# A change to a kernel

A Trainium2 kernel in raw Bass. Each change is traced through the code before it is run; then its result is given, and at the end why.

## The inputs

From the reference program:

~~~python
D_MODEL = 1024
BATCH = 1
SEQ = 512
DEPTH = 2
CHUNK = 64
N_MIXERS = 4
HEAD_DIM = 64
ROT_DIM = HEAD_DIM // 4
ROPE_THETA = 500000.0
NORM_EPS = 1e-6
QBLK = 128
NEG_INF = -1e30
A_HEADS = D_MODEL // HEAD_DIM
A_KV_HEADS = 4
WINDOW = 128
WIN_CHUNKS = WINDOW // CHUNK
B_HEADS = D_MODEL // (2 * HEAD_DIM)
C_HEADS = D_MODEL // HEAD_DIM
C_LOOKBACK = 8
MAX_REL = 256
D_HEADS = D_MODEL // HEAD_DIM
D_KV_HEADS = 4
IDX_HEADS = 8
IDX_DIM = 64
TOPK_MAX = 256
D_FF = 2816
CONV_W = 3
A_IN = (A_HEADS + 2 * A_KV_HEADS) * HEAD_DIM
B_IN = 3 * B_HEADS * 2 * HEAD_DIM
C_IN = 3 * C_HEADS * HEAD_DIM
D_IN = (D_HEADS + 2 * D_KV_HEADS) * HEAD_DIM + IDX_HEADS * IDX_DIM + IDX_DIM + IDX_HEADS
kernel_name = 'hybrid_chunk_causal_interleaved_trunk'
_drawn_inputs = setup_inputs
def setup_inputs(seed: int = 0) -> dict:
    key = jax.random.key(seed)
    ks = iter(jax.random.split(key, 32))
    f32 = jnp.float32
    def w(shape, fan_in):
        return jax.random.normal(next(ks), shape, f32) * fan_in ** -0.5
    def gain(shape):
        return 1.0 + 0.02 * jax.random.normal(next(ks), shape, f32)
    def small(shape, sc):
        return sc * jax.random.normal(next(ks), shape, f32)
    na, nb, nc, nd = (_n_layers_of(i) for i in range(N_MIXERS))
    x = jax.random.normal(next(ks), (BATCH, SEQ, D_MODEL), f32)
    offset = jax.random.randint(next(ks), (BATCH, 1), 0, 4096, dtype=jnp.int32)
    positions = (offset + jnp.arange(SEQ, dtype=jnp.int32)[None, :]).astype(jnp.int32)
    return {
        'x': x,
        'positions': positions,
        'attn_norm': gain((DEPTH, D_MODEL)),
        'ffn_norm': gain((DEPTH, D_MODEL)),
        'ffn_w_up': w((DEPTH, D_MODEL, 2 * D_FF), D_MODEL),
        'ffn_conv_w': w((DEPTH, CONV_W, D_FF), CONV_W),
        'ffn_conv_b': small((DEPTH, D_FF), 0.02),
        'ffn_w_down': w((DEPTH, D_FF, D_MODEL), D_FF),
        'a_w_in': w((na, D_MODEL, A_IN), D_MODEL),
        'a_sinks': small((na, A_HEADS), 0.5),
        'a_w_out': w((na, A_HEADS * HEAD_DIM, D_MODEL), A_HEADS * HEAD_DIM),
        'b_w_in': w((nb, D_MODEL, B_IN), D_MODEL),
        'b_lam_q1': small((nb, HEAD_DIM), 0.1),
        'b_lam_k1': small((nb, HEAD_DIM), 0.1),
        'b_lam_q2': small((nb, HEAD_DIM), 0.1),
        'b_lam_k2': small((nb, HEAD_DIM), 0.1),
        'b_subln': gain((nb, 2 * HEAD_DIM)),
        'b_w_out': w((nb, B_HEADS * 2 * HEAD_DIM, D_MODEL), B_HEADS * 2 * HEAD_DIM),
        'c_w_in': w((nc, D_MODEL, C_IN), D_MODEL),
        'c_rel_bias': small((nc, C_HEADS, 2 * MAX_REL + 1), 0.1),
        'c_w_out': w((nc, C_HEADS * HEAD_DIM, D_MODEL), C_HEADS * HEAD_DIM),
        'd_w_in': w((nd, D_MODEL, D_IN), D_MODEL),
        'd_idx_knorm': gain((nd, IDX_DIM)),
        'd_w_out': w((nd, D_HEADS * HEAD_DIM, D_MODEL), D_HEADS * HEAD_DIM),
        'final_norm': gain((D_MODEL,)),
    }
def setup_inputs(seed=0):
    import zlib
    import numpy as np
    out = dict(_drawn_inputs(seed))
    spreads = {}
    factors = {'attn_norm': 2.726,
     'ffn_conv_b': 3.625,
     'a_sinks': 64.0,
     'b_lam_q2': 190.151,
     'b_subln': 49.122,
     'final_norm': 23.215}
    for name, (base, spread) in spreads.items():
        noise = np.random.default_rng([zlib.crc32(name.encode()), seed]).standard_normal(out[name].shape)
        drawn = base * np.exp(spread * noise) if base else spread * noise
        out[name] = __import__('jax').numpy.asarray(drawn.astype(out[name].dtype))
    for name, factor in factors.items():
        out[name] = (out[name] * factor).astype(out[name].dtype)
    return out
~~~

## The kernel

This version passes the check below. Parts that the changes do not touch are left out, as marked.

~~~python
from contextlib import ExitStack
from itertools import chain
import math
import concourse.bass as bass
from concourse import mybir
P = 128
T = 512
NT = T // P
D = 1024
KC = D // P
HD = 64
UW = 384
# ... lines 13 to 18 left out
THETA, ROT = 500000.0, HD // 4
HALF = ROT // 2
LAMBDA_INIT = 0.8 - 0.6 * math.exp(-0.3 * 1)
TWO_PI_PARTS = (6.28125, 0.0019350051879882812, 3.019916050561733e-07)
# ... lines 23 to 28 stand in the diff
for _name, _n, _cols, _dmas, _cut in (
        ("attnA", UA, KC * UW, 3, 4), ("outA", OB, KC * ODC * P, 1, 4),
        ("up0", FB, KC * 2 * P, 2, 1), ("down0", FB, D, 1, 2),
        ("attnB", UB, KC * UW, 3, 4), ("outB", OB, KC * ODC * P, 1, 4),
        ("up1", FB, KC * 2 * P, 2, 1), ("down1", FB, D, 1, 2)):
    PHASES[_name] = (_first, _n, _cols, _dmas, _landed, _cut, _parts)
    _first += _n
    _landed += 16 * _dmas * (_n // 2)
    _parts += _cut * _n
ORDER = list(PHASES)
# ... lines 39 to 45 stand in the diff
F32 = mybir.dt.float32
F32R = mybir.dt.float32r
BF16 = mybir.dt.bfloat16
I32 = mybir.dt.int32
class Chain:
    def __init__(self, eng, sem):
        self.eng, self.sem, self.base, self.k = eng, sem, 0, 0
# ... lines 53 to 59 left out
    def enter(self, r, per, at=0):
        self.start, self.per = self.base + self.k - per * at, per
# ... lines 62 to 65 left out
def trunk(nc, x, positions, attn_norm, ffn_norm, ffn_w_up, ffn_conv_w, ffn_conv_b, ffn_w_down,
# ... lines 67 to 69 left out
    with ctx:
        def sb(name, shape, dt=F32, stack=ctx):
            return stack.enter_context(nc.sbuf_tensor(name, shape, dt))
        def sem(name):
            return ctx.enter_context(nc.semaphore(name))
        xT = sb("xT", [P, KC, T])
        h_hi = sb("h_hi", [P, KC, T], F32R)
        h_lo = sb("h_lo", [P, KC, T], F32R)
        raw = sb("raw", [P, 2, KC * UW])
        w_hi = sb("w_hi", [P, 2, KC * UW], F32R)
        w_lo = sb("w_lo", [P, 2, KC * UW], F32R)
# ... lines 81 to 84 left out
        ident = sb("ident", [P, P])
# ... lines 86 to 89 left out
        vecT = sb("vecT", [P, 2, R_ALL])
# ... lines 91 to 104 left out
        with ExitStack() as st:
            ot_hi = sb("ot_hi", [P, KC, T], F32R, st)
            ot_lo = sb("ot_lo", [P, KC, T], F32R, st)
            qk = sb("qk", [P, NT, UW], F32, st)
# ... lines 109 to 123 left out
        with ExitStack() as st:
            x_tok = sb("x_tok", [P, NT, D], F32, st)
            grow = sb("grow", [KC, P], F32, st)
            vrow = sb("vrow", [P, 2, P], F32, st)
            pos_i = sb("pos_i", [NT, P], I32, st)
            pos_f = sb("pos_f", [NT, P], F32, st)
            posT = sb("posT", [P, NT], F32, st)
# ... lines 131 to 139 left out
        ps = ctx.enter_context(nc.psum_tensor("ps", [P, 8, T], F32))
# ... lines 141 to 145 left out
        x_landed = [sem(f"x_landed{t}") for t in range(NT)]
# ... lines 147 to 151 left out
        hi_done = sem("hi_done")
        lo_done = sem("lo_done")
# ... lines 154 to 156 left out
        posT_tr = sem("posT_tr")
        posT_done = sem("posT_done")
        ang_done = sem("ang_done")
        trig_done = sem("trig_done")
        vecT_tr = sem("vecT_tr")
# ... lines 162 to 167 stand in the diff
        sq_done = sem("sq_done")
        ss_done = sem("ss_done")
        ms_done = sem("ms_done")
        ln_done = sem("ln_done")
        rstd_done = sem("rstd_done")
        hhi_done = sem("hhi_done")
        hlo_done = sem("hlo_done")
        proj_done = sem("proj_done")
# ... lines 176 to 207 left out
        y_act = sem("y_act")
        y_dve = sem("y_dve")
        gain_landed = sem("gain_landed")
# ... lines 211 to 216 stand in the diff
            return t if isinstance(u, int) and u == 0 else PJ[t % 2]
        def values(kind, dst, s, t, bank):
            src = ps[:, bank, 2 * P:UW]
# ... lines 220 to 230 left out
        def outputs_a(dst, u, t, e):
            rows = slice(e * HD, (e + 1) * HD)
# ... lines 233 to 241 left out
        def cols(ph):
            return PHASES[ph][2]
        def parts(ph):
            return PHASES[ph][5]
        def part_done(ph, i, c=None):
            n = parts(ph)
            return i * n + (PHASES[ph][6] + (n if c is None else c + 1))
# ... lines 249 to 251 left out
        NORM = {"A": 0, "F0": 1, "B": 2, "F1": 3, "end": 4}
        PHASE = {"A": "attnA", "B": "attnB"}
# ... lines 254 to 259 left out
        def wait_used(eng, ph, i):
            l = layer(ph)
            if ph[:4] == "attn":
                eng.wait_ge(proj_done, i * NT + (NT * (UNIT0[ph[4]] + 1)))
# ... lines 264 to 272 left out
        def _(sp):
            xv = x.rearrange("b (t p) d -> p (b t) d", p=P)
            sp.dma_start(pos_i[:, :], positions.rearrange("b (t p) -> (b t) p", p=P))\
# ... lines 276 to 282 stand in the diff
                wv = w[0].rearrange("(k p) n -> p k n", p=P)
                rv = raw[:, s, :].rearrange("p (k n) -> p k n", k=KC)
                sp.dma_start(rv[:, chunks, 0:qw], wv[:, chunks, bass.ds(i * qw, qw)]).then_inc(signal, 16)
                for side in range(2):
                    at = qw + side * kvw
                    sp.dma_start(rv[:, chunks, at:at + kvw],
                                 wv[:, chunks, bass.ds(i * kvw + (D if side == 0 else v_at(ph)), kvw)])\
                      .then_inc(signal, 16)
            def load(ph, s, turn, wait):
                i = 2 * turn + s
                if wait == "own":
                    sp.wait_ge(lo_done, part_done(ph, i - 2))
                elif wait == "before":
                    q = ORDER[ORDER.index(ph) - 1]
                    sp.wait_ge(lo_done, part_done(q, n_blocks(q) - 2 + s))
                if ph[:4] == "attn":
                    load_attn(ph, s, i, slice(0, KC), raw_landed[s])
                elif ph[:3] == "out":
                    w = a_w_out if ph == "outA" else b_w_out
                    wv = w[0].rearrange("(k p) n -> p k n", p=P)
                    rv = raw[:, s, 0:cols(ph)].rearrange("p (k n) -> p k n", k=KC)
                    sp.dma_start(rv, wv[:, :, bass.ds(i * ODC * P, ODC * P)])\
                      .then_inc(raw_landed[s], 16)
                elif ph[:2] == "up":
                    wv = ffn_w_up[int(ph[2])].rearrange("(k p) n -> p k n", p=P)
                    rv = raw[:, s, 0:cols(ph)].rearrange("p (k g n) -> p k g n", k=KC, g=2)
                    for g in range(2):
                        sp.dma_start(rv[:, :, g, :], wv[:, :, bass.ds(i * P + g * F, P)])\
                          .then_inc(raw_landed[s], 16)
                else:
                    wv = ffn_w_down[int(ph[4])].rearrange("(f p) n -> p f n", p=P)
                    sp.dma_start(raw[:, s, 0:D], wv[:, bass.ds(i, 1), :])\
                      .then_inc(raw_landed[s], 16)
            def v_at(ph):
                return D + 256 if ph == "attnA" else 2 * D
            def vectors(l):
                n = CONVW * FB
                sp.dma_start(vrow[R_CONVW:R_CONVW + n, l, :],
                             ffn_conv_w[l].rearrange("c (f p) -> (c f) p", p=P)).then_inc(vec_landed, 16)
                sp.dma_start(vrow[R_CONVB:R_CONVB + FB, l, :],
                             ffn_conv_b[l].rearrange("(f p) -> f p", p=P)).then_inc(vec_landed, 16)
                sp.dma_start(vrow[R_ATTN:R_ATTN + KC, l, :],
                             attn_norm[l].rearrange("(f p) -> f p", p=P)).then_inc(vec_landed, 16)
                sp.dma_start(vrow[R_FFN:R_FFN + KC, l, :],
# ... lines 327 to 332 stand in the diff
            sp.dma_start(vrow[R_FINAL:R_FINAL + KC, 1, :],
                         final_norm.rearrange("(f p) -> f p", p=P)).then_inc(vec_landed, 16)
            sp.dma_start(vrow[R_SUBLN:R_SUBLN + 1, 1, :], b_subln).then_inc(vec_landed, 16)
            sp.dma_start(sink_in[:, :], a_sinks.partition_broadcast(P)).then_inc(sink_landed, 16)
            for i, v in enumerate((b_lam_q1, b_lam_k1, b_lam_q2, b_lam_k2)):
                sp.dma_start(lam[:, i, :], v.partition_broadcast(P)).then_inc(lam_landed, 16)
            for ph in ORDER:
# ... lines 340 to 345 left out
                else:
                    with sp.Fori(1, n_blocks(ph) // 2) as r:
# ... lines 348 to 351 left out
            for b in range(2 * NT):
                sp.wait_ge(y_dve if b % 2 else y_act, b // 2 + 1)
                at = slice(b // NT * half, (b // NT + 1) * half)
                sp.dma_start(ov[:, b % NT, at], x_tok[:, b % NT, at]).then_inc(stored, 16)
            sp.wait_ge(stored, 16 * 2 * NT)
        @block.gpsimd
        def _(pool):
            pool.memset(ident[:, :], 0.0).then_inc(const_done, 1)
            pool.wait_ge(const_done, 1)
            pool.affine_select(out=ident[:, :], in_=ident[:, :], compare_op=ALU.not_equal, fill=1.0,
# ... lines 362 to 369 left out
            for row in (0, HD):
                pool.memset(mask_q[row:row + 1, 0:HD], 1.0).then_inc(const_done, 1)
                pool.memset(mask_q[row + 32:row + 33, HD:P], 1.0).then_inc(const_done, 1)
                pool.memset(mask_k[row:row + 1, 0:HD], NEG).then_inc(const_done, 1)
# ... lines 374 to 388 stand in the diff
                pe.matmul(out_, a_lo, b_hi, start=start, stop=False)
                pe.matmul(out_, a_hi, b_lo, start=False, stop=False)
# ... lines 391 to 408 stand in the diff
                pe.transpose(ps[:, TB, 0:R_FINAL], vrow[0:R_FINAL, 0, :], ident[0:R_FINAL, 0:R_FINAL])
                pe.transpose(ps[:, TB, P:P + R_ALL], vrow[0:R_ALL, 1, :],
                             ident[0:R_ALL, 0:R_ALL]).then_inc(vecT_tr, 1)
# ... lines 412 to 421 left out
            def projection(kind, u, s, tiles):
                ph = PHASE[kind]
                wh = w_hi[:, s, :].rearrange("p (k n) -> p k n", k=KC)
                wl = w_lo[:, s, :].rearrange("p (k n) -> p k n", k=KC)
                tile0 = NT * (u + UNIT0[kind])
# ... lines 427 to 433 stand in the diff
                    tok = slice(t * P, (t + 1) * P)
                    if kc == 0 and not first_unit:
                        unit1 = isinstance(u, int) and u == 1 and t < 2
# ... lines 437 to 443 stand in the diff
                                        start=(kc == 0 and m == 0), stop=(kc == KC - 1 and m == 2))
                        n += 1
                        if kc == KC - 1 and m == 2:
# ... lines 447 to 452 stand in the diff
            def transposes(bank, blocks, inputs):
                for (c, i) in zip(blocks, inputs):
                    ins = pe.transpose(ps[:, bank, c * P:(c + 1) * P], i, ident[:, :])
                return ins
            def fill_qk(kind, u, c):
# ... lines 458 to 460 left out
                        pe.wait_ge(oln_done, u - 1)
                if not (isinstance(u, int) and u == 0):
                    pe.wait_ge(tlo_done, fill_no(kind, u, c) - 1)
# ... lines 464 to 471 stand in the diff
                slabs = projection(kind, 1, 1, (0, 1))
                if kind == "A":
                    run(slabs, 3)
                    little_vectors()
                    run(slabs, 3)
                    pe.wait_ge(vecT_done, 2)
                else:
                    run(slabs, 6)
                for c in range(QFILLS[kind]):
                    fill_qk(kind, 0, c)
                run(slabs, 3)
# ... lines 483 to 485 left out
                run(slabs, 24)
            def scores_a(u, t):
# ... lines 488 to 490 left out
                    pe.wait_ge(plo_done, tile_no("A", u, t - 2))
                q = slice(t * P, (t + 1) * P)
                lo = 0 if t else P
                keys = slice((t - 1) * P if t else 0, (t + 1) * P)
                for e in range(2):
                    rows = slice(e * HD, (e + 1) * HD)
# ... lines 497 to 506 left out
                pe.wait_ge(p_done, tile_no("A", u, t))
# ... lines 508 to 512 left out
            def values_a(u, t):
                pe.wait_ge(plo_done, tile_no("A", u, t))
# ... lines 515 to 518 left out
                for kt in (0, 1) if t else (1,):
                    v = t - 1 + kt
                    ins = hi_lo(ps[:, OBK, :], v_hi[:, u % 2, v, :], v_lo[:, u % 2, v, :],
# ... lines 522 to 524 left out
            def unit_a(u):
                more = u + 1 < UA
                if u + 2 < UA:
                    ahead = projection("A", u + 2, u % 2, (0, 1))
                elif more:
                    ahead = out_ahead(0, (0, 1), range(4))
                else:
                    ahead = chain(out_ahead(0, (2,), range(6)), out_ahead(0, (0, 1), range(4, 6)),
                                  out_ahead(0, (3,), range(6)))
                slabs = chain(projection("A", u + 1, (u + 1) % 2, (2, 3)) if more else (), ahead)
# ... lines 535 to 603 left out
            def unit_b(u, s, more=True, more2=True):
# ... lines 605 to 611 left out
                slabs = chain(projection("B", u + 1, 1 - s, (2, 3)) if more else (), ahead)
# ... lines 613 to 641 left out
            def out_products(l, dc, chunks):
                ph, s = ("outA", "outB")[l], dc // ODC % 2
                wh = w_hi[:, s, 0:cols(ph)].rearrange("p (k n) -> p k n", k=KC)
                wl = w_lo[:, s, 0:cols(ph)].rearrange("p (k n) -> p k n", k=KC)
# ... lines 646 to 651 left out
            def out_ahead(l, dcs, chunks):
                ph = ("outA", "outB")[l]
                for kc in chunks:
                    for dc in dcs:
                        pe.wait_ge(lo_done, part_done(ph, dc // ODC, kc * parts(ph) // KC))
# ... lines 657 to 667 left out
            def out_projection(l):
                pe.wait_ge(olo_done, NT * UA + UB * l)
                norm = NORM["F0"] if l == 0 else NORM["F1"]
                for dc in range(KC):
                    if dc >= 4:
                        pe.wait_ge(x_ready, KC * norm + dc - 3)
                    ahead = OUT_AHEAD[l] if dc < 4 else 0
                    ph = ("outA", "outB")[l]
                    for c in range(parts(ph)):
                        n = KC // parts(ph)
                        rows = range(max(ahead, c * n), (c + 1) * n)
                        if rows:
                            pe.wait_ge(lo_done, part_done(ph, dc // ODC, c))
# ... lines 681 to 685 left out
            def up_pair(l, r, is_first):
                ph, norm = f"up{l}", NORM["F0"] if l == 0 else NORM["F1"]
                for s in range(2):
                    pe.wait_ge(lo_done, part_done(ph, r * 2 + s))
                    if not is_first:
                        pe.wait_ge(u_done, r * 2 + (FB * l + s - 1))
                    wh = w_hi[:, s, 0:cols(ph)].rearrange("p (k g n) -> p k g n", k=KC, g=2)
                    wl = w_lo[:, s, 0:cols(ph)].rearrange("p (k g n) -> p k g n", k=KC, g=2)
                    if is_first:
                        pe.wait_ge(x_ready, KC * norm + (6 if s == 0 else KC))
# ... lines 696 to 698 left out
                    for g, kc in order:
                        if is_first and s == 0 and g == 0:
                            pe.wait_ge(hlo_done, KC * norm + kc + 1)
# ... lines 702 to 707 left out
            def down_pair(l, r, is_first, is_last):
# ... lines 709 to 716 left out
                for s, dc in order:
                    part = dc * parts(ph) // KC
                    if (s, part) not in begun:
                        pe.wait_ge(lo_done, part_done(ph, r * 2 + s, part))
# ... lines 721 to 753 left out
            def back(dc, tiles):
                for t in tiles:
                    at = slice(dc % 4 * P, (dc % 4 + 1) * P)
# ... lines 757 to 760 left out
            pe.wait_ge(x_ready, KC * NORM["end"] + 4)
# ... lines 762 to 764 left out
            pe.wait_ge(x_ready, KC * NORM["end"] + 7)
# ... lines 766 to 771 left out
            pe.wait_ge(ln_done, NORM["end"] + 1)
# ... lines 773 to 775 left out
        def _(act):
            def high(ph, s, turn, used=None, c=0, wait=None):
                if c >= parts(ph):
                    return
                n = cols(ph) // parts(ph)
                at = slice(c * n, (c + 1) * n)
                if used is not None and c == 0:
                    wait_used(act, *used)
                if c == 0 if wait is None else wait:
                    act.wait_ge(raw_landed[s], landed(ph, s, turn) if isinstance(turn, int)
                                else turn * (16 * PHASES[ph][3]) + landed(ph, s, 0))
                act.activation(w_hi[:, s, at], raw[:, s, at], ACT.Copy).then_inc(hi_done, 1)
            def high_after(ph, b, c=0):
                if b + 2 < n_blocks(ph):
                    high(ph, b % 2, b // 2 + 1, (ph, b), c)
                elif ph != ORDER[-1]:
                    high(ORDER[ORDER.index(ph) + 1], b % 2, 0, (ph, b), c)
# ... lines 793 to 795 left out
            def gained(norm, dc, gain):
                act.wait_ge(x_ready, KC * norm + dc + 1)
                dst, done = (y_feat, y_done) if norm == NORM["end"] else (h_hi, hhi_done)
                act.activation(dst[:, dc, :], xT[:, dc, :], ACT.Copy, scale=gain).then_inc(done, 1)
            def square(norm, dc):
                if KC * (norm - 1) + dc >= 2:
                    act.wait_ge(ss_done, KC * (norm - 1) + dc - 1)
                act.activation(sq[:, dc % 2, :], xT[:, dc, :], ACT.Square).then_inc(sq_done, 1)
            def rsqrt(norm, dst, src, scale=1.0):
                if norm != NORM["A"]:
                    act.wait_ge(ms_done, norm)
                act.activation(dst, src, ACT.Ln, bias=eps[:, :], scale=scale).then_inc(ln_done, 1)
                act.wait_ge(ln_done, norm + 1)
                act.activation(dst, dst, ACT.Exp, scale=-0.5).then_inc(rstd_done, 1)
            def take(kind, u, s, t):
                n = u * NT + (NT * UNIT0[kind] + t)
                if isinstance(u, int) and u == 0 and t == 0:
                    act.wait_ge(rstd_done, NORM[kind] + 1)
                act.wait_ge(proj_done, n + 1)
                b = pj(u, t)
                bank, scale = ps[:, b, :], rstd_tok[:, t:t + 1]
                if kind == "A":
                    act.activation(qk[:, t, 5 * HD:6 * HD], bank[:, 4 * HD:5 * HD], ACT.Copy, scale=scale)
                    act.activation(qk[:, t, 0:5 * HD], bank[:, 0:5 * HD], ACT.Copy, scale=scale)
                else:
                    act.activation(qk[:, t, 0:2 * P], bank[:, 0:2 * P], ACT.Copy, scale=scale)
                dst, src = values(kind, v_hi, s, t, b)
                act.activation(dst, src, ACT.Copy, scale=scale).then_inc(proj_out, 1)
            def high_qk(kind, u, c):
                act.wait_ge(tr_done, fill_no(kind, u, c))
                act.activation(qt_hi[:, c, :], ps[:, qk_bank(u, c), :], ACT.Copy).then_inc(thi_done, 1)
            def high_p(kind, u, t):
                act.wait_ge(ptr_done, tile_no(kind, u, t))
                act.activation(*probs(kind, pt_hi, t), ACT.Copy).then_inc(phi_done, 1)
            def exps_a(u, t):
# ... lines 831 to 833 left out
                for h in range(4):
                    s = ps[:, s_bank(t) + h // 2, (h % 2) * 256 + lo:(h % 2 + 1) * 256]
                    ins = act.activation(prob[:, t % 2, h * 256 + lo:(h + 1) * 256], s, ACT.Exp,
                                         bias=nb[:, t, h:h + 1], scale=SCALE,
                                         accum_out=rowsum[:, t, h:h + 1])
                ins.then_inc(exp_done, 1)
            def exps_b(u, t):
                n = (t + 1) * P
                act.wait_ge(nb_done, u * NT + (NT * UNIT0["B"] + t + 1))
                for e in range(2):
                    ins = act.activation(prob[:, t % 2, e * T:e * T + n], ps[:, s_bank(t) + e, 0:n],
                                         ACT.Exp, bias=nb[:, t, e:e + 1], scale=SCALE,
# ... lines 846 to 850 left out
            act.activation(sin16[:, :, 0:HALF], ang[:, :, :], ACT.Sin, scale=-1.0)
            act.activation(sin16[:, :, HALF:ROT], ang[:, :, :], ACT.Sin).then_inc(trig_done, 1)
            act.preload_act_table_set("natural_log_exp_and_others")
            def square_tokens(t):
                act.wait_ge(x_landed[t], 16)
                if t:
# ... lines 857 to 880 stand in the diff
                exps(0, 0)
                take(kind, 1, 1, 0)
                if kind == "A":
                    act.wait_ge(lam_sum, 1)
                    act.activation(lam_s[:, 2:4], lam_s[:, 0:2], ACT.Exp).then_inc(lam_exp, 1)
            def high_out_a(u, t):
                act.wait_ge(pv_done, NT * u + t + 1)
                for e in range(2):
                    dst, src = outputs_a(ot_hi, u, t, e)
                    ins = act.activation(dst, src, ACT.Copy)
                ins.then_inc(ohi_done, 1)
            def weights(u, c):
                if u < UA - 1:
                    high_after("attnA", u, c)
            first_scores("A", exps_a)
            for u in range(UA):
# ... lines 897 to 899 left out
                if more:
                    take("A", u + 1, (u + 1) % 2, 1)
# ... lines 902 to 905 left out
                if more:
                    take("A", u + 1, (u + 1) % 2, 2)
                weights(u, 2)
                exps_a(u, 2)
                if more:
                    take("A", u + 1, (u + 1) % 2, 3)
# ... lines 912 to 921 left out
                if u == UA - 2:
                    high_whole("attnA", UA - 1)
                high_out_a(u, 2)
                high_p("A", u, 3)
                if more2:
                    take("A", u + 2, u % 2, 0)
# ... lines 928 to 930 left out
            def after_out(l):
                ph, norm = ("outA", "outB")[l], NORM["F0"] if l == 0 else NORM["F1"]
                for b in range(OB):
                    for e in range(ODC):
                        dc = ODC * b + e
                        gained(norm, dc, vecT[:, l, R_FFN + dc:R_FFN + dc + 1])
# ... lines 937 to 940 left out
            def high_u(l, s, f):
                act.wait_ge(u_done, f + (FB * l + 1))
                act.activation(u_hi[:, s, :], u_all[:, bass.ds(f, 1), :], ACT.Copy).then_inc(uhi_done, 1)
# ... lines 944 to 979 left out
            def rsqrt_head(u):
# ... lines 981 to 984 left out
                act.activation(rstd[:, :], rstd[:, :], ACT.Exp, scale=-0.5).then_inc(orstd_done, 1)
            def high_out_b(u):
                act.wait_ge(otmp_done, u + 1)
                act.activation(ot_hi[:, bass.ds(u, 1), :], htmp[:, 0, :], ACT.Copy).then_inc(ohi_done, 1)
# ... lines 989 to 1044 left out
            act.wait_ge(rstd_done, NORM["end"] + 1)
            for b in range(0, 2 * NT, 2):
                act.wait_ge(y_tr, b + 1)
                act.activation(x_tok[:, b % NT, b // NT * (D // 2):(b // NT + 1) * (D // 2)], ps[:, b, :],
                               ACT.Copy, scale=rstd_tok[:, b % NT:b % NT + 1]).then_inc(y_act, 1)
        @block.vector
        def _(dve):
            own = Chain(dve, dve_self)
            def low_w(ph, s, i, c=0):
                if c >= parts(ph):
                    return
                n = cols(ph) // parts(ph)
                at = slice(c * n, (c + 1) * n)
                dve.wait_ge(hi_done, part_done(ph, i, c))
                dve.tensor_tensor(w_lo[:, s, at], raw[:, s, at], w_hi[:, s, at].bitcast(F32),
                                  ALU.subtract).then_inc(lo_done, 1)
# ... lines 1061 to 1078 left out
            def low_h(norm, kc, gain):
                dve.wait_ge(hhi_done, KC * norm + kc + 1)
                dve.scalar_tensor_tensor(out=h_lo[:, kc, :], in0=xT[:, kc, :], scalar=gain,
                                         in1=h_hi[:, kc, :].bitcast(F32), op0=ALU.mult,
                                         op1=ALU.subtract).then_inc(hlo_done, 1)
            def rope(kind, u):
# ... lines 1085 to 1089 left out
                lo, hi = slice(0, HALF), slice(HALF, ROT)
                dve.wait_ge(proj_out, u * NT + (NT * (UNIT0[kind] + 1)))
                own.mark(dve.tensor_tensor(a, x_[:, :, :, 0:ROT], c.broadcast_to((P, NT, nh, ROT)), ALU.mult))
                own.mark(dve.tensor_tensor(b[:, :, :, lo], x_[:, :, :, hi],
                                           s[:, :, :, lo].broadcast_to((P, NT, nh, HALF)), ALU.mult))
                own.link(dve.tensor_tensor(b[:, :, :, hi], x_[:, :, :, lo],
                                           s[:, :, :, hi].broadcast_to((P, NT, nh, HALF)), ALU.mult))
                dve.tensor_tensor(x_[:, :, :, 0:ROT], a, b, ALU.add).then_inc(rope_done, 1)
            def low_v(kind, u, s, t):
# ... lines 1099 to 1101 left out
                dve.scalar_tensor_tensor(out=dst, in0=src, scalar=rstd_tok[:, t:t + 1],
                                         in1=values(kind, v_hi, s, t, b)[0].bitcast(F32), op0=ALU.mult,
                                         op1=ALU.subtract).then_inc(vlo_done, 1)
            def low_qk(kind, u, c):
                dve.wait_ge(thi_done, fill_no(kind, u, c))
                dve.tensor_tensor(qt_lo[:, c, :], ps[:, qk_bank(u, c), :], qt_hi[:, c, :].bitcast(F32),
                                  ALU.subtract).then_inc(tlo_done, 1)
            def low_p(kind, u, t):
                dve.wait_ge(phi_done, tile_no(kind, u, t))
                dst, src = probs(kind, pt_lo, t)
                dve.tensor_tensor(dst, src, probs(kind, pt_hi, t)[0].bitcast(F32), ALU.subtract)\
                   .then_inc(plo_done, 1)
            def maxima_a(u, t):
# ... lines 1115 to 1119 left out
                own.link(dve.scalar_tensor_tensor(out=nb[:, t, :], in0=den[:, t, :], scalar=SCALE,
                                                  in1=sink, op0=ALU.mult, op1=ALU.min))
                dve.tensor_tensor(sd[:, t, :], nb[:, t, :], sink, ALU.subtract).then_inc(nb_done, 1)
            def divide_a(u, t):
# ... lines 1124 to 1129 left out
                dve.tensor_tensor(p, p, r, ALU.mult).then_inc(p_done, 1)
            def maxima_b(u, t):
# ... lines 1132 to 1135 left out
                dve.tensor_scalar(nb[:, t, 0:2], den[:, t, 0:2], SCALE, None, ALU.mult)\
                   .then_inc(nb_done, 1)
            def combine_b(u, t):
# ... lines 1139 to 1141 left out
                own.link(dve.tensor_scalar(rden[:, t, 2:3], rden[:, t, 1:2], neglam[:, :], None, ALU.mult))
                p0, p1 = prob[:, t % 2, 0:n], prob[:, t % 2, T:T + n]
                own.link(dve.tensor_scalar(p1, p1, rden[:, t, 2:3], None, ALU.mult))
                dve.scalar_tensor_tensor(out=p0, in0=p0, scalar=rden[:, t, 0:1], in1=p1, op0=ALU.mult,
                                         op1=ALU.add).then_inc(p_done, 1)
# ... lines 1147 to 1153 stand in the diff
                                       invf[:, :].unsqueeze(1).broadcast_to((P, NT, HALF)), ALU.mult))
            own.link(dve.tensor_scalar(turns[:, :, :], ang[:, :, :], 1.0 / (2 * math.pi), ROUND,
                                       ALU.mult, ALU.add))
            own.link(dve.tensor_scalar(turns[:, :, :], turns[:, :, :], ROUND, None, ALU.subtract))
            for part in TWO_PI_PARTS:
                own.link(dve.scalar_tensor_tensor(out=ang[:, :, :], in0=turns[:, :, :], scalar=-part,
                                                  in1=ang[:, :, :], op0=ALU.mult, op1=ALU.add))
            own.link(dve.tensor_scalar(ang[:, :, :], ang[:, :, :], PI_BELOW, -PI_BELOW, ALU.min, ALU.max))
            own.link(dve.tensor_scalar(angneg[:, :, :], ang[:, :, :], -1.0, None, ALU.mult))
            own.link(dve.tensor_tensor(angneg[:, :, :], ang[:, :, :], angneg[:, :, :], ALU.max))
# ... lines 1164 to 1177 stand in the diff
                dve.tensor_copy(vecT[:, 0, R_FFN:R_FINAL], ps[:, TB, R_FFN:R_FINAL]).then_inc(vecT_done, 1)
                dve.tensor_copy(vecT[:, 1, :], ps[:, TB, P:P + R_ALL]).then_inc(vecT_done, 1)
                dve.wait_ge(sink_landed, 16)
                own.link(dve.tensor_scalar(nsink[:, :].rearrange("p (u e c) -> p u e c", u=UA, e=2),
                                           sink_in[:, :].rearrange("p (u c e) -> p u e c", u=UA, e=2),
                                           -1.0, None, ALU.mult))
            def lambda_sums():
                dve.wait_ge(lam_landed, 64)
                for i in range(2):
                    ins = dve.tensor_tensor_reduce(lam[:, 2 * i, :], lam[:, 2 * i, :], lam[:, 2 * i + 1, :],
                                                   1.0, 0.0, ALU.mult, ALU.add, lam_s[:, i:i + 1])
# ... lines 1189 to 1191 left out
            def lambda_of_sums():
                dve.wait_ge(lam_exp, 1)
                own.link(dve.tensor_tensor(neglam[:, :], lam_s[:, 3:4], lam_s[:, 2:3], ALU.subtract))
                own.link(dve.tensor_scalar(neglam[:, :], neglam[:, :], LAMBDA_INIT, None, ALU.subtract))
                own.link(dve.tensor_scalar(gainB[:, :], vecT[:, 1, R_SUBLN:R_SUBLN + 1], 1.0 - LAMBDA_INIT,
                                           None, ALU.mult))
# ... lines 1198 to 1207 stand in the diff
                maxima(0, 0)
                maxima(0, 1)
                if kind == "A":
                    lambda_sums()
# ... lines 1212 to 1215 left out
            def low_out_a(u, t):
                dve.wait_ge(ohi_done, NT * u + t + 1)
                for e in range(2):
                    dst, src = outputs_a(ot_lo, u, t, e)
                    ins = dve.tensor_tensor(dst, src, outputs_a(ot_hi, u, t, e)[0].bitcast(F32),
                                            ALU.subtract)
                    if e == 0:
                        own.mark(ins)
                ins.then_inc(olo_done, 1)
            def weights_a(u, c):
# ... lines 1226 to 1232 stand in the diff
                divide_a(u, 1)
                if more:
                    low_v("A", u + 1, (u + 1) % 2, 1)
# ... lines 1236 to 1258 left out
                if u == UA - 2:
                    low_whole("attnA", UA - 1)
# ... lines 1261 to 1271 left out
            def add_to_stream(norm, done, n, banks, gain, weights):
                late = KC + 1 if norm == NORM["B"] else 2 if gain else 1
                for dc in range(KC + late):
                    if dc < KC:
                        dve.wait_ge(done, n + dc + 1)
                        dve.tensor_tensor(xT[:, dc, :], xT[:, dc, :], ps[:, banks[dc % len(banks)], :],
                                          ALU.add).then_inc(x_ready, 1)
                    if gain and 1 <= dc <= KC:
                        low_h(norm, dc - 1, vecT[:, gain[0], gain[1] + dc - 1:gain[1] + dc])
# ... lines 1281 to 1283 left out
            def after_out(l):
# ... lines 1285 to 1288 left out
                add_to_stream(NORM["F0"] if l == 0 else NORM["F1"], oproj_done, KC * l, OUT_BANKS[l],
                              (l, R_FFN), weights)
            def low_u(l, s, f):
                dve.wait_ge(uhi_done, f + (FB * l + 1))
                dve.tensor_tensor(u_lo[:, s, :], u_all[:, bass.ds(f, 1), :].rearrange("p a b -> p (a b)"),
                                  u_hi[:, s, :].bitcast(F32), ALU.subtract).then_inc(ulo_done, 1)
            def gate(l, s, f):
                def w(row):
                    return vecT[:, l, bass.ds(f + row, 1)]
# ... lines 1298 to 1303 left out
                dve.scalar_tensor_tensor(out=c[:, 2:], in0=a[:, 0:T - 2], scalar=w(R_CONVW),
                                         in1=c[:, 2:], op0=ALU.mult, op1=ALU.add).then_inc(conv_done, 1)
# ... lines 1306 to 1308 left out
                dve.tensor_tensor(u_all[:, bass.ds(f, 1), :].rearrange("p a b -> p (a b)"), gated[:, s, :],
                                  a, ALU.mult).then_inc(u_done, 1)
            def feed_forward(l):
                up, down = f"up{l}", f"down{l}"
                dve.wait_ge(rstd_done, (NORM["F0"] if l == 0 else NORM["F1"]) + 1)
# ... lines 1314 to 1338 left out
            def norm_head(u):
                dve.wait_ge(orstd_done, u + 1)
                dve.scalar_tensor_tensor(out=htmp[:, 0, :], in0=ps[:, OBK, :], scalar=gainB[:, :],
                                         in1=rstd[:, :], op0=ALU.mult, op1=ALU.mult).then_inc(otmp_done, 1)
            def low_out_b(u):
                dve.wait_ge(ohi_done, u + (NT * UA + 1))
                dve.tensor_tensor(ot_lo[:, bass.ds(u, 1), :].rearrange("p a b -> p (a b)"), htmp[:, 0, :],
                                  ot_hi[:, bass.ds(u, 1), :].rearrange("p a b -> p (a b)").bitcast(F32),
                                  ALU.subtract).then_inc(olo_done, 1)
# ... lines 1348 to 1407 left out
            dve.wait_ge(rstd_done, NORM["end"] + 1)
            for b in range(1, 2 * NT, 2):
                dve.wait_ge(y_tr, b + 1)
                dve.tensor_scalar(x_tok[:, b % NT, b // NT * (D // 2):(b // NT + 1) * (D // 2)], ps[:, b, :],
                                  rstd_tok[:, b % NT:b % NT + 1], None, ALU.mult).then_inc(y_dve, 1)
# ... lines 1413 to 1434 left out
~~~

## The check

Each version is built for the chip and then run in the instruction-level simulator with its race detector on. The run must end, and the outputs must be finite and agree with the reference within bounds. A version can fail by a data race, a semaphore race, a deadlock, NaN or inf, wrong values, a read of memory that it has not written, or a refusal by the build. The simulator fills memory that was never written with NaN and refuses most reads of bytes that still belong to an earlier tile. The race detector takes semaphore waits and drains, with what follows from them, as order. Queue order serves between TensorE's matmuls and transposes, except in the row-tile case below; on another engine it does not order a compute instruction's write after an earlier compute instruction's read, whatever the distance. It also counts as data races, when nothing orders them, two engines on one PSUM bank and 32-partition quadrant, reads included; two matmuls from different row tiles of one tiling mode into one bank and quadrant; and two Pool instructions in which different Q7 cores both read or both write the same 16 partitions, the cores being counted from each operand's start partition. A wait on an engine's compute instruction covers its earlier compute instructions. Most reads of SBUF or PSUM bytes last written under another tensor's name are refused, padding included.

## Change 1, to the kernel above

~~~diff
--- before.py
+++ after.py
@@ -23,6 +23,7 @@
 ROUND = 12582912.0
 PI_BELOW = 3.1415925
 UA, UB = 4, 8
+FIRST_BACK = 3
 OB, ODC = 4, 2
 PHASES = {}
 _first = _landed = _parts = 0
@@ -39,7 +40,6 @@
 PER_UNIT_B = 3 + 4 * 4
 R_CONVW, R_CONVB, R_ATTN, R_FFN, R_FINAL, R_SUBLN, R_ALL = 0, 66, 88, 96, 104, 112, 113
 CONSTS = 1 + HALF + 4 + 10
-FIRST_LOWS = 2
 ALU = mybir.AluOpType
 ACT = mybir.ActivationFunctionType
 AX = mybir.AxisListType
@@ -162,6 +162,10 @@
         vecT_done = sem("vecT_done")
         lam_sum = sem("lam_sum")
         lam_exp = sem("lam_exp")
+        x_tr0 = sem("x_tr0")
+        x_ready0 = sem("x_ready0")
+        hhi_done0 = sem("hhi_done0")
+        hlo_done0 = sem("hlo_done0")
         x_tr = sem("x_tr")
         x_sq = sem("x_sq")
         x_ready = sem("x_ready")
@@ -211,6 +215,12 @@
         half_landed = sem("half_landed")
         stored = sem("stored")
         dve_self = sem("dve_self")
+        def first_x(kc, t=None):
+            if t is None:
+                return ps[:, 4 + kc // 2, (kc % 2) * 2 * P:(kc % 2 + 1) * 2 * P]
+            return ps[:, 4 + kc // 2, (kc % 2 * 2 + t % 2) * P:(kc % 2 * 2 + t % 2 + 1) * P]
+        def pair_cols(pair):
+            return slice(pair * 2 * P, (pair + 1) * 2 * P)
         def qk_bank(u, c):
             return (TB, 2, 3)[c] if isinstance(u, int) and u == 0 else TB
         def pj(u, t):
@@ -276,7 +286,7 @@
               .then_inc(pos_landed, 16)
             sp.dma_start(grow[:, :], attn_norm[0].rearrange("(k p) -> k p", p=P))\
               .then_inc(gain_landed, 16)
-            for t in range(NT):
+            for t in range(2):
                 sp.dma_start(x_tok[:, t, :], xv[:, t, :]).then_inc(x_landed[t], 16)
             def load_attn(ph, s, i, chunks, signal):
                 w, qw, kvw = (a_w_in, 256, 64) if ph == "attnA" else (b_w_in, P, P)
@@ -327,6 +337,8 @@
                              ffn_norm[l].rearrange("(f p) -> f p", p=P)).then_inc(vec_landed, 16)
             load_attn("attnA", 0, 0, slice(0, KC // 2), half_landed)
             load_attn("attnA", 0, 0, slice(KC // 2, KC), raw_landed[0])
+            for t in range(2, NT):
+                sp.dma_start(x_tok[:, t, :], xv[:, t, :]).then_inc(x_landed[t], 16)
             load("attnA", 1, 0, None)
             vectors(0)
             vectors(1)
@@ -374,15 +386,6 @@
                 pool.memset(mask_k[row:row + 1, 3 * HD:4 * HD], NEG).then_inc(const_done, 1)
                 pool.memset(mask_k[row + 32:row + 33, 0:2 * HD], NEG).then_inc(const_done, 1)
             pool.wait_ge(const_done, CONSTS)
-            def low(ph, s, i):
-                n = cols(ph) // parts(ph)
-                for c in range(parts(ph)):
-                    at = slice(c * n, (c + 1) * n)
-                    pool.wait_ge(hi_done, part_done(ph, i, c))
-                    pool.tensor_tensor(w_lo[:, s, at], raw[:, s, at], w_hi[:, s, at].bitcast(F32),
-                                       ALU.subtract).then_inc(lo_done, 1)
-            for i in range(FIRST_LOWS):
-                low("attnA", i, i)
         @block.tensor
         def _(pe):
             def hi_lo(out_, a_hi, a_lo, b_hi, b_lo, start, stop):
@@ -391,18 +394,15 @@
                 return pe.matmul(out_, a_hi, b_hi, start=False, stop=stop)
             pe.wait_ge(ident_done, 1)
             pe.wait_ge(pos_done, 1)
-            pe.transpose(ps[:, 7, 0:NT], pos_f[:, :], ident[0:NT, 0:NT]).then_inc(posT_tr, 1)
+            pe.transpose(ps[:, 0, 0:NT], pos_f[:, :], ident[0:NT, 0:NT]).then_inc(posT_tr, 1)
             pe.wait_ge(gain_landed, 16)
-            pe.transpose(ps[:, 6, 0:KC], grow[:, :], ident[0:KC, 0:KC]).then_inc(posT_tr, 1)
-            for t in range(NT):
+            pe.transpose(ps[:, 1, 0:KC], grow[:, :], ident[0:KC, 0:KC]).then_inc(posT_tr, 1)
+            for t in range(2):
                 pe.wait_ge(x_landed[t], 16)
                 for kc in range(KC):
-                    if t == 0 and kc == 6:
-                        pe.wait_ge(posT_done, 2)
-                    ins = pe.transpose(ps[:, kc, t * P:(t + 1) * P], x_tok[:, t, kc * P:(kc + 1) * P],
-                                       ident[:, :])
-                    if t == NT - 1:
-                        ins.then_inc(x_tr, 1)
+                    ins = pe.transpose(first_x(kc, t), x_tok[:, t, kc * P:(kc + 1) * P], ident[:, :])
+                    if t == 1:
+                        ins.then_inc(x_tr0, 1)
             pe.wait_ge(const_done, CONSTS)
             def little_vectors():
                 pe.wait_ge(vec_landed, 16 * 10)
@@ -427,7 +427,7 @@
                 coming = tiles[0] == 0
                 first_unit = isinstance(u, int) and u == 0
                 order = [(t, kc) for t in tiles for kc in range(KC)]
-                if coming and first_unit:
+                if first_unit and (coming or kind == "A"):
                     order.sort(key=lambda x: x[1])
                 n = 0
                 for t, kc in order:
@@ -437,7 +437,7 @@
                         pe.wait_ge(vlo_done, tile0 + (t - NT + 1 if unit1 else t - 1))
                     if t == 0 and kc % 2 == 0:
                         pe.wait_ge(lo_done, part_done(ph, u, kc // 2))
-                    if first_unit and t == 0:
+                    if first_unit and t == (2 if kind == "A" else 0):
                         pe.wait_ge(hlo_done, KC * NORM[kind] + kc + 1)
                     for m, (a, b) in enumerate(((h_lo, wh), (h_hi, wl), (h_hi, wh))):
                         ins = pe.matmul(ps[:, pj(u, t), 0:UW], a[:, kc, tok], b[:, kc, :],
@@ -447,6 +447,30 @@
                             ins.then_inc(proj_done, 1)
                         if n % 4 == 0:
                             yield
+            def first_pair():
+                wh = w_hi[:, 0, :].rearrange("p (k n) -> p k n", k=KC)
+                wl = w_lo[:, 0, :].rearrange("p (k n) -> p k n", k=KC)
+                pe.wait_ge(posT_done, 2)
+                for kc in range(KC):
+                    if kc % 2 == 0:
+                        pe.wait_ge(lo_done, part_done("attnA", 0, kc // 2))
+                    pe.wait_ge(hlo_done0, kc + 1)
+                    for t in range(2):
+                        tok = slice(t * P, (t + 1) * P)
+                        ins = hi_lo(ps[:, t, 0:UW], h_hi[:, kc, tok], h_lo[:, kc, tok],
+                                    wh[:, kc, :], wl[:, kc, :], start=(kc == 0), stop=(kc == KC - 1))
+                        if kc == KC - 1:
+                            ins.then_inc(proj_done, 1)
+                    if kc >= FIRST_BACK:
+                        for t in range(2, NT):
+                            pe.wait_ge(x_landed[t], 16)
+                        for k in (2 * (kc - FIRST_BACK), 2 * (kc - FIRST_BACK) + 1):
+                            if k >= KC:
+                                continue
+                            pe.wait_ge(x_ready0, k + 1)
+                            for t in range(2, NT):
+                                ins = pe.transpose(first_x(k, t), x_tok[:, t, k * P:(k + 1) * P], ident[:, :])
+                            ins.then_inc(x_tr, 1)
             def run(slabs, k):
                 for _ in range(k):
                     next(slabs, None)
@@ -464,8 +488,13 @@
                 transposes(qk_bank(u, c), range(NT), [qk[:, t, c * P:(c + 1) * P] for t in range(NT)])\
                     .then_inc(tr_done, 1)
             def start_unit0(kind):
-                slabs = chain(projection(kind, 0, 0, (0, 1)), projection(kind, 0, 0, (2, 3)))
-                run(slabs, 12 + 8)
+                if kind == "A":
+                    first_pair()
+                    slabs = projection(kind, 0, 0, (2, 3))
+                    run(slabs, 8)
+                else:
+                    slabs = chain(projection(kind, 0, 0, (0, 1)), projection(kind, 0, 0, (2, 3)))
+                    run(slabs, 12 + 8)
                 if kind == "B":
                     mean_square_tok(NORM["B"])
                 run(slabs, 4)
@@ -857,24 +886,34 @@
                     act.wait_ge(x_sq, t)
                 act.activation(sq[:, :, :].rearrange("p a b -> p (a b)"), x_tok[:, t, :], ACT.Square,
                                accum_out=x_ss[:, t:t + 1]).then_inc(x_sq, 1)
+            def gained0(pair, kc):
+                act.wait_ge(x_ready if pair else x_ready0, kc + 1)
+                at = pair_cols(pair)
+                act.activation(h_hi[:, kc, at], xT[:, kc, at], ACT.Copy,
+                               scale=vecT[:, 0, R_ATTN + kc:R_ATTN + kc + 1])\
+                   .then_inc(hhi_done if pair else hhi_done0, 1)
+            def high0(c):
+                if c == 0:
+                    act.wait_ge(half_landed, 16 * 3)
+                high("attnA", 0, 0, None, c, wait=(c == 2))
             square_tokens(0)
-            square_tokens(1)
             for kc in range(KC):
-                gained(NORM["A"], kc, vecT[:, 0, R_ATTN + kc:R_ATTN + kc + 1])
-                if kc == 0:
-                    act.wait_ge(half_landed, 16 * 3)
-                if kc < 4:
-                    high("attnA", 0, 0, None, kc, wait=(kc == 2))
-            square_tokens(2)
-            square_tokens(3)
+                gained0(0, kc)
+                if kc % 2 == 0:
+                    high0(kc // 2)
+            for t in range(1, NT):
+                square_tokens(t)
             act.wait_ge(const_done, CONSTS)
             act.wait_ge(x_sq, NT)
             rsqrt(NORM["A"], rstd_tok[:, :], x_ss[:, :], 1.0 / D)
-            high("attnA", 1, 0, None, 0)
-            for t in range(NT):
+            for kc in range(KC):
+                gained0(1, kc)
+                if kc % 4 == 3:
+                    take("A", 0, 0, kc // 4)
+            for t in range(2, NT):
+                high("attnA", 1, 0, None, 2 * (t - 2))
+                high("attnA", 1, 0, None, 2 * (t - 2) + 1, wait=False)
                 take("A", 0, 0, t)
-                if t < NT - 1:
-                    high("attnA", 1, 0, None, t + 1)
             def first_scores(kind, exps):
                 for c in range(QFILLS[kind]):
                     high_qk(kind, 0, c)
@@ -1147,7 +1186,7 @@
             dve.wait_ge(pos_landed, 16)
             dve.tensor_copy(pos_f[:, :], pos_i[:, :]).then_inc(pos_done, 1)
             dve.wait_ge(posT_tr, 1)
-            dve.tensor_copy(posT[:, :], ps[:, 7, 0:NT]).then_inc(posT_done, 1)
+            dve.tensor_copy(posT[:, :], ps[:, 0, 0:NT]).then_inc(posT_done, 1)
             dve.wait_ge(posT_done, 1)
             dve.wait_ge(const_done, 1 + HALF)
             own.link(dve.tensor_tensor(ang[:, :, :], posT[:, :].unsqueeze(2).broadcast_to((P, NT, HALF)),
@@ -1164,14 +1203,32 @@
             dve.tensor_scalar(angcos[:, :, :], angneg[:, :, :], -1.0, math.pi / 2, ALU.mult, ALU.add)\
                .then_inc(ang_done, 1)
             dve.wait_ge(posT_tr, 2)
-            dve.tensor_copy(vecT[:, 0, R_ATTN:R_ATTN + KC], ps[:, 6, 0:KC]).then_inc(posT_done, 1)
+            dve.tensor_copy(vecT[:, 0, R_ATTN:R_ATTN + KC], ps[:, 1, 0:KC]).then_inc(posT_done, 1)
             dve.wait_ge(posT_done, 2)
-            for kc in range(KC + 2):
-                if kc < KC:
-                    dve.wait_ge(x_tr, kc + 1)
-                    dve.tensor_copy(xT[:, kc, :], ps[:, kc, :]).then_inc(x_ready, 1)
-                if kc >= 2:
-                    low_h(NORM["A"], kc - 2, vecT[:, 0, R_ATTN + kc - 2:R_ATTN + kc - 1])
+            def copy_x(pair, kc):
+                dve.wait_ge(x_tr if pair else x_tr0, kc + 1)
+                dve.tensor_copy(xT[:, kc, pair_cols(pair)], first_x(kc)).then_inc(x_ready if pair else x_ready0, 1)
+            def low_h0(pair, kc):
+                dve.wait_ge(hhi_done if pair else hhi_done0, kc + 1)
+                at = pair_cols(pair)
+                dve.scalar_tensor_tensor(out=h_lo[:, kc, at], in0=xT[:, kc, at],
+                                         scalar=vecT[:, 0, R_ATTN + kc:R_ATTN + kc + 1],
+                                         in1=h_hi[:, kc, at].bitcast(F32), op0=ALU.mult,
+                                         op1=ALU.subtract).then_inc(hlo_done if pair else hlo_done0, 1)
+            copy_x(0, 0)
+            copy_x(0, 1)
+            for kc in range(KC):
+                if kc % 2 == 0:
+                    low_w("attnA", 0, 0, kc // 2)
+                low_h0(0, kc)
+                if kc + 2 < KC:
+                    copy_x(0, kc + 2)
+            copy_x(1, 0)
+            copy_x(1, 1)
+            for kc in range(KC):
+                low_h0(1, kc)
+                if kc + 2 < KC:
+                    copy_x(1, kc + 2)
             def little_vectors():
                 dve.wait_ge(vecT_tr, 1)
                 dve.tensor_copy(vecT[:, 0, 0:R_ATTN], ps[:, TB, 0:R_ATTN])
@@ -1198,10 +1255,14 @@
             def first_scores(kind, maxima, divide):
                 for t in range(NT):
                     low_v(kind, 0, 0, t)
+                    if kind == "A" and t >= 2:
+                        low_w("attnA", 1, 1, t - 2)
                 if kind == "A":
                     dve.wait_ge(trig_done, 1)
                 rope(kind, 0)
                 if kind == "A":
+                    for c in range(2, 4):
+                        low_w("attnA", 1, 1, c)
                     little_vectors()
                 for c in range(QFILLS[kind]):
                     low_qk(kind, 0, c)
@@ -1226,7 +1287,6 @@
                 if u < UA - 1:
                     low_after("attnA", u, c)
             first_scores("A", maxima_a, divide_a)
-            dve.wait_ge(lo_done, part_done("attnA", FIRST_LOWS - 1))
             for u in range(UA):
                 more, more2 = u + 1 < UA, u + 2 < UA
                 low_p("A", u, 0)
~~~

### Trace

1. The hunks, in order.
 - `FIRST_BACK = 3` is added and `FIRST_LOWS` is removed.
 - Four semaphores are added: `x_tr0`, `x_ready0`, `hhi_done0`, `hlo_done0`.
 - `first_x` maps chunk kc to half of PSUM bank 4 + kc//2. `pair_cols` picks 256 columns of xT.
 - SP loads x tiles 0 and 1 first, and tiles 2 and 3 after the first attnA weights.
 - Pool loses its `low` loop on w_lo.
 - PE puts the position and gain transposes in banks 0 and 1, and x tiles 0 and 1 in banks 4 to 7.
 - The projection ordering and the `hlo_done` wait move to tile 2 for kind A.
 - `first_pair` is new, and `start_unit0` calls it.
 - ACT gets `gained0` and `high0`, and its takes are reordered.
 - DVE reads banks 0 and 1, and gets `copy_x`, `low_h0` and extra `low_w` calls. The wait on `lo_done` before the unit loop goes.

2. SP order. Do the late x loads stall anything? Tiles 2 and 3 are issued with no wait ahead of them, before `load("attnA", 1, 0, None)`. PE waits `x_landed[2]` and `x_landed[3]` at 16 from kc=3 on, and ACT's `square_tokens(t)` waits for its own tile. Each x tile has its own semaphore, so no wait can be met by a different transfer.

3. Weight splitting. The removed Pool loop waited on `hi_done` per part and incremented `lo_done` four times for each of blocks 0 and 1. DVE now calls `low_w("attnA", 0, 0, c)` at kc = 0, 2, 4, 6, then `low_w("attnA", 1, 1, c)` for c = 0, 1 after `low_v` of tiles 2 and 3, then c = 2, 3 after rope. The total is again 8, all from one engine in order. ACT supplies `hi_done` parts 1 to 4 through `high0(kc // 2)` and parts 5 to 8 around `take` 2 and 3. The removed wait on `lo_done` ordered Pool against DVE; DVE now makes those increments itself. This closes.

4. Small transposes. `posT` is read from bank 0 and the gain from bank 1. PE writes bank 1 while DVE may read bank 0, which are different banks. `first_pair` waits `posT_done` 2 before its matmuls on banks 0 and 1, so DVE has finished both reads. The gain copy is also the source of the `vecT` scale; ACT's `x_ready0` wait covers that earlier DVE write.

5. First pair, placement of the writes. The PE loop is `for t in range(2)`, then `for kc in range(KC)`, writing `first_x(kc, t)`. For t=1:
 - kc=0: bank 4 + 0 = 4, columns (0·2+1)·128 = 128:256, then x_tr0 = 1.
 - kc=1: bank 4 + 0 = 4, columns (1·2+1)·128 = 384:512, then x_tr0 = 2.
 - kc=2: bank 5, columns 128:256, x_tr0 = 3.
 - kc=7: bank 7, columns 384:512, x_tr0 = 8.
Two consecutive chunks share a bank, whereas the old code gave each kc a bank of its own.

6. Suspicion: can DVE read bank 4 for chunk 0 while PE still writes bank 4 for chunk 1? The reader is `dve.wait_ge(x_tr if pair else x_tr0, kc + 1)` and then `tensor_copy(xT[:, kc, pair_cols(pair)], first_x(kc))`. For copy_x(0, 0) the wait is x_tr0 >= 1, met by the kc=0 transpose. The operand is bank 4, columns 0:256, all 128 partitions. The kc=1, t=1 transpose is PE's very next instruction, with no wait between, and writes bank 4, columns 384:512, on the same four quadrants.

7. Does any other edge order that pair? DVE's earlier waits are `posT_tr` 1 and 2, `const_done` and its own semaphores; all the PE increments among them precede the x transposes. On the PE side, nothing between kc=0 and kc=1 waits on DVE, since the next waits are `const_done` and then `posT_done` 2. So the write at kc=1 is neither before nor after the read. The columns are disjoint, but the Trainium skill's PSUM page says that TensorE writing and VectorE reading one bank and quadrant collide even at disjoint columns, and the check counts this as a race. The same holds for chunks 2/3 in bank 5, 4/5 in bank 6 and 6/7 in bank 7, except where DVE happens to run late.

8. Second pair, writes onto banks that DVE may still be reading from the first. At kc=3 PE has passed hlo_done0 >= 4. DVE's order is copy 0, copy 1, low_h0 0, copy 2, low_h0 1, copy 3, low_h0 2, copy 4, low_h0 3. Thus copies 0 to 4 are complete and bank 4 is free. At kc=4, hlo_done0 >= 5 covers copy 5, so bank 5 is free. At kc=6, hlo_done0 >= 7 covers copy 7, so bank 7 is free. At kc=7, k is 8 and 9 and is skipped. These writes are ordered.

9. Second pair, DVE's reads. For k=0 PE transposes tiles 2 and 3 into bank 4, columns 0:256, and raises x_tr to 1. It then waits `x_ready0 >= 2`, long met, and writes k=1 into bank 4, columns 256:512. DVE's copy_x(1, 0) waits only x_tr >= 1. Before it stands low_h0(0, 7), which needs `hhi_done0` 8 from ACT, and ACT's chain needs x_ready0 and weights, nothing from PE's k=1. The same unordered bank sharing appears a second time.

10. Remaining places. On ACT, takes 0 and 1 come after gained0(1, 3) and gained0(1, 7), which need x_ready 4 and 8. PE gets `x_tr` to 8 during kc=6 and needs only pair-0 lows and lo_done 4, none of which waits for a take. No cycle appears. xT halves are written and read under the same tensor name, and x_ready and hlo_done still end at 8. `transpose` output is fp32 in PSUM, `tensor_copy` reads PSUM on VectorE, and both are legal.

11. Weighing. The counts and cycles close, and no operand looks illegal. The first thing met is the read of bank 4 by copy_x(0, 0) against PE's kc=1 transpose of tile 1, with no edge in either direction under any schedule; step 9 repeats it later. The forecast is a data race as a PSUM bank conflict between TensorE and VectorE.

Verdict before the run: it fails with a data race (chance of passing: 6 in 100).

### Result

The version failed with a data race.

~~~text
PsumBankConflict: PSUM bank conflict (core 0): DVE READ(ps) and the earlier PE WRITE(ps) both use PSUM bank 4, partitions 0-31, and nothing orders them: the earlier instruction is PE instruction #12 and engine DVE is only synchronized with PE instructions through #11.
Prior Instruction I-407 :  PE Matmult out=[dt.float32@ps_set+2432:[[4096, 128], [1, 128]]] in=[dt.float32@ident_set:[[128, 128], [1, 128]], dt.float32@x_tok_set+1152:[[4096, 128], [1, 128]]] start_tensor_calc=True stop_tensor_calc=True is_transpose=True tile_size=(128, 128) tile_position=(0, 0)  update:S[x_tr0]++1
Current Instruction I-5272 : DVE TensorCopy wait:S[x_tr0]>=1 out=[dt.float32@xT_set:[[4096, 128], [1, 256]]] in=[dt.float32@ps_set+2048:[[4096, 128], [1, 256]]]  update:S[x_ready0]++1
~~~

## Trying a fix

Steps 6 and 7 found it. PE #12 (I-407, offset 2432, columns 384:512 of bank 4) is chunk 1 of tile 1; the DVE read I-5272 of bank 4 waits only x_tr0>=1, PE #11. Both pairs need the bank's second chunk, per step 9.

~~~diff
--- before.py
+++ after.py
@@ -1207,5 +1207,5 @@
             dve.wait_ge(posT_done, 2)
             def copy_x(pair, kc):
-                dve.wait_ge(x_tr if pair else x_tr0, kc + 1)
+                dve.wait_ge(x_tr if pair else x_tr0, kc // 2 * 2 + 2)
                 dve.tensor_copy(xT[:, kc, pair_cols(pair)], first_x(kc)).then_inc(x_ready if pair else x_ready0, 1)
             def low_h0(pair, kc):
~~~

Each copy now waits for counts 2, 4, 6 or 8, so both chunks of its bank are written. PE reaches each odd chunk without that copy: x_ready0 counts only first-pair copies, and the second pair's chunks come two per kc. The first-pair reads of each bank are covered by hlo_done0. No cycle appears. The remaining risk is a second fault in the reordered ACT takes, in the low_w calls or in left-out lines. Chance of passing: 85 in 100.

The patched version passed the check.

The run confirms that the whole-bank waits close the reported pair and its repeat in the second pair; it was not run on a chip. The patch cures the fault with one line. It gives up only the overlap of an even chunk's copy with the next chunk's transpose, which shared its bank. Raising `x_tr0` and `x_tr` after odd chunks alone, with the waits' counts changed to match, would be another place (not run).

## Why change 1 failed

The deciding rule, in the check and in the Trainium skill's PSUM page, is that two engines on one bank and quadrant, with nothing to order them, conflict even at disjoint columns. In the passing kernel each chunk had its own bank, `ps[:, kc, ...]`, and `x_tr` rose after the bank's last write.

A chip could be harmed too: by that page an overlap in time raises `PSUM_COLLISION` and can give the reader wrong data (not run).

The trace in hindsight. The forecast was right. Steps 5 to 7 decided it, and the message confirms their pair.

Step 10 has one false phrase: PE "needs only pair-0 lows and lo_done 4". By kc=6 it also waits `posT_done` at 2, `x_landed` of tiles 2 and 3 at 16, and `x_ready0`, up to 8. None of these waits for a take, so its finding of no cycle stands. Step 7 has two slips that change nothing: its list of DVE's earlier waits omits `pos_landed`, which a DMA raises, and its exception "where DVE happens to run late" does not hold in the check, since running late adds no edge.

The second fault, step 9's, is real by the code but was not reached by the first run. The patched version does not have it, since `copy_x(1, 0)` there waits `x_tr` at 2. The pass also supports step 3 and step 10's finding of no cycle on the simulator. It supports step 8 as well: `x_ready0` at `k + 1` is left as it was and for k=0 covers only copy 0, so the order of PE's new write to bank 4 after copy 1 comes from the `lo_done` and `hlo_done0` waits. The first of each, at 1, already gives it, since copy 1 stands before `low_w("attnA", 0, 0, 0)` and `low_h0(0, 0)` on DVE.

To carry over. When a change packs two chunks into one PSUM bank that each had a bank before, check each read by another engine against every TensorE write to the same bank and quadrant, at whatever columns. Each such write must be ordered before the read, as by a semaphore value that covers it, or after the read, as by a wait of TensorE on the reader.
